# A change to a kernel

A Trainium2 kernel in raw Bass. Each change is traced through the code before it is run; then its result is given, and at the end why.

## The inputs

From the reference program:

~~~python
D_MODEL = 1024
BATCH = 1
SEQ = 128
DEPTH = 4
DEC_BATCH = 1
DEC_SEQ = 256
PAST_LEN = 128
GRID_W = 64
N_MIXERS = 3
N_GMLP_LAYERS = (DEPTH + 2) // 3
N_SSD_LAYERS = (DEPTH + 1) // 3
N_HGRN_LAYERS = DEPTH // 3
ALPHA = (2.0 * DEPTH) ** 0.25
BETA = (8.0 * DEPTH) ** -0.25
LN_EPS = 1e-5
GMLP_CHUNK = 128
GMLP_WIDTH = 2 * D_MODEL
GMLP_GROUPS = 8
GMLP_GROUP_DIM = GMLP_WIDTH // GMLP_GROUPS
SSD_INNER = 2 * D_MODEL
SSD_HEADDIM = 64
SSD_HEADS = SSD_INNER // SSD_HEADDIM
SSD_GROUPS = 4
SSD_STATE = 128
SSD_CONV = 3
SSD_CHUNK = 128
SSD_CONV_DIM = SSD_INNER + 2 * SSD_GROUPS * SSD_STATE
SSD_IN_DIM = SSD_INNER + SSD_CONV_DIM + 2 * SSD_HEADS
HGRN_HEADS = 8
HGRN_KDIM = 128
HGRN_VDIM = D_MODEL // HGRN_HEADS
HGRN_KW = HGRN_HEADS * HGRN_KDIM
HGRN_VW = HGRN_HEADS * HGRN_VDIM
HGRN_CHUNK = 64
HGRN_IN_DIM = 3 * HGRN_KW + 2 * HGRN_VW
N_EXPERTS = 16
N_EXPERT_GROUPS = 4
EXPERTS_PER_GROUP = N_EXPERTS // N_EXPERT_GROUPS
TOP_K = 2
D_EXPERT = 256
~~~

The reference program's inputs, by name, type and shape:

~~~text
x_prompt: float32 [1, 128, 1024]
x_sample: float32 [1, 256, 1024]
state_ssd: float32 [1, 1, 2, 32, 64, 128]
state_hgrn: float32 [1, 1, 2, 8, 128, 128]
c: float32 [1, 1024]
c_ctx: float32 [1024]
w_mod: float32 [4, 1024, 6144]
b_mod: float32 [4, 6144]
ln_g: float32 [4, 2, 1024]
ln_b: float32 [4, 2, 1024]
gmlp_w_in: float32 [2, 1024, 4096]
gmlp_ln_g: float32 [2, 2048]
gmlp_ln_b: float32 [2, 2048]
gmlp_w_s: float32 [2, 8, 128, 128]
gmlp_b_s: float32 [2, 8, 128]
gmlp_w_out: float32 [2, 2048, 1024]
ssd_w_in: float32 [1, 1024, 5184]
ssd_conv_w: float32 [1, 3, 3072]
ssd_conv_b: float32 [1, 3072]
ssd_dt_bias: float32 [1, 2, 32]
ssd_a_log: float32 [1, 2, 32]
ssd_d_skip: float32 [1, 32]
ssd_norm_g: float32 [1, 2048]
ssd_w_out: float32 [1, 2048, 1024]
hgrn_w_in: float32 [1, 1024, 5120]
hgrn_lb_logits: float32 [4, 2, 1024]
hgrn_norm_g: float32 [1, 128]
hgrn_w_out: float32 [1, 1024, 1024]
moe_w_router: float32 [1024, 16]
moe_b_router: float32 [16]
moe_w_gu: float32 [4, 16, 1024, 512]
moe_w_down: float32 [4, 16, 256, 1024]
~~~

## The kernel

This version passes the check below. Parts that the changes do not touch are left out, as marked.

~~~python
import math
from contextlib import ExitStack
import concourse.bass as bass
import numpy as np
from concourse import mybir
F32 = mybir.dt.float32
F32R = mybir.dt.float32r
U32 = mybir.dt.uint32
I32 = mybir.dt.int32
BF16 = mybir.dt.bfloat16
ALU = mybir.AluOpType
ACT = mybir.ActivationFunctionType
AX = mybir.AxisListType
P = 128
D = 1024
KD = D // P
LC, LS = 128, 256
T = LC + LS
NT = T // P
DEPTH = 4
# ... lines 21 to 26 left out
SH, SP_, SG_, SN = 32, 64, 4, 128
SI = SH * SP_
SSD_IN = 2 * SI + 2 * SG_ * SN + 2 * SH
HH = 8
LEVELS = 7
# ... lines 32 to 62 left out
        for _ in range(n):
# ... lines 64 to 88 left out
        for what, _ in moe_order(l):
# ... lines 90 to 92 left out
    slots, fills, before, held, count, narrow, i = [], [], [], {}, [0] * RING, 0, 0
# ... lines 94 to 117 left out
def trunk(nc, A, O):
# ... lines 119 to 122 left out
    nth = [0]
# ... lines 124 to 129 left out
    with ctx:
# ... lines 131 to 155 left out
        ident = fixed("ident", [P, P])
# ... lines 157 to 163 left out
        def ar(name, shape, dt=F32, kb=0.0):
            return at(name, shape, dt, AR + int(kb * KB))
        def yr(name, shape, dt=F32, kb=0.0):
            assert kb * KB + 4 * int(np.prod(shape[1:])) <= 12 * KB, name
            return at(name, shape, dt, yoff + int(kb * KB))
# ... lines 169 to 233 left out
        ctm = ar("ctm", [P, 2, T + 4], F32, 82)
        szt = ar("szt", [P, 2, T], F32, 78)
        sgy = ar("sgy", [P, 2, T], F32, 81)
        ssq = ar("ssq", [P, 2, T], F32, 84)
        srr = ar("srr", [P, T], F32, 87)
        sout = ar("sout", [P, 2, T], F32, 0)
        s0 = yr("s0", [P, 2, 512], F32, 0)
        s1 = yr("s1", [P, 2, 512], F32, 4)
        xdd = yr("xdd", [P, 2, 512], F32, 8)
        dtw = ar("dtw", [P, 6, NT * 64], F32, 82)
        hq = ar("hq", [P, HH, T], F32, 0)
        hk = ar("hk", [P, 2, HH, T], F32, 12)
        hoh = ar("hoh", [P, HH, T], F32R, 12)
# ... lines 247 to 252 stand in the diff
        hs0 = yr("hs0", [P, 2, HH, P], F32, 0)
        hqe = yr("hqe", [P, 2, LS], F32, 8)
        hkh = ar("hkh", [P, 2, P], F32, 82)
        hkt = ar("hkt", [P, 2, P], F32, 83)
        hs1 = ar("hs1", [P, 2, P], F32, 84)
        hsto = [ar("hsto0", [P, P], F32, 75.5), yr("hsto1", [P, P], F32, 11.5)]
        hmask = ar("hmask", [P, T], F32, 86)
        lbt2 = ar("lbt", [P, 96], F32, 75.5)
        hed = ar("hed", [P, 2], F32, 85)
        hon = ar("hon", [P, 2, T], F32, 80)
        hrt = ar("hrt", [P, NT, HH], F32, 83)
        hrr = ar("hrr", [P, NT, HH], F32, 83.25)
        ps = ctx.enter_context(nc.psum_tensor("ps", [P, 8, 512], F32))
        def bank(b):
            return ps[:, b, 0:T]
        raw_in = [sem(f"raw_in{i}") for i in range(RING)]
        hst_out = [sem(f"hst_out{d}") for d in range(2)]
        names = """cols_in x_in consts_set hi_ready lo_ready sub_done w_sub wq_ready mac_step mod_summed mod_read cond_ready
# ... lines 271 to 277 left out
            xdd_ready st_done s1_ready stout_read seg_done seg_ready exp_ready ce_exp ce_ready w_ready ydone y_read
            z_act gz_ready gy_ready gsq_ready syh_ready syl_ready rms_done rms_std
            hgrn_in q_evac f_act k_ready f_ln scan_ready vi_evac u_sub u_exp uw_ready lv_done lv_read
            kh_exp kh_ready khT_done khT_read hst_done hs1_ready qe_exp qe_ready o_done o_read
            hms_done hstd rr_ready bc_done g_evac hg_act gated hon_ready hoh_ready hol_ready hmask_set conv_pad st_out edec_ready lb_act lb_vec""".split()
        S = {n: sem(n) for n in names}
# ... lines 284 to 287 left out
        def _(sp):
            def load(c, src):
                p = held_before[c]
                if p is None:
                    if slot_of[c] >= RAW:
                        sp.wait_ge(S["sub_done"], nth[2 * c])
                elif chunk_rows[p] > 0:
                    sp.wait_ge(S["sub_done"], nth[2 * p] + 2)
                elif chunk_rows[p] == 0:
# ... lines 297 to 299 left out
                fill(c, src)
            def fill(c, src):
                dst = ring[:, slot_of[c], :].rearrange("p (k n) -> p k n", k=src.shape[1])
                sp.dma_start(dst, src).then_inc(raw_in[slot_of[c]], 16)
# ... lines 304 to 318 left out
            for j in range(START_MODS):
                load_mod(0, j)
                if j == 3:
                    sp.dma_start(x[:, :, :], A["x_t"]).then_inc(S["x_in"], 16)
                    sp.dma_start(h32[:, :, 0:LS], A["pos_t"]).then_inc(S["x_in"], 16)
                    sp.dma_start(ident[:, :], A["masks"][:, 0:P]).then_inc(S["x_in"], 16)
                    sp.dma_start(le0[:, :], A["masks"][:, P:2 * P]).then_inc(S["const_in"], 16)
                    sp.dma_start(wrt[:, :, :], A["w_router"].rearrange("(k p) e -> p k e", p=P)).then_inc(S["router_in"], 16)
            for l in range(DEPTH):
# ... lines 328 to 363 left out
                else:
# ... lines 365 to 367 left out
                    sp.dma_start(lvl[:, :, :], A["levels"]).then_inc(S["hgrn_in"], 16)
                    sp.dma_start(hs0[:, :, :, :], A["s_hgrn"]).then_inc(S["hgrn_in"], 16)
# ... lines 370 to 392 left out
            sp.dma_start(O["y_t"], x[:, :, :]).then_inc(S["out_done"], 16)
            sp.wait_ge(S["out_done"], 16)
            sp.wait_ge(S["st_out"], 16 * 2 * SG_)
            for d in range(2):
                sp.wait_ge(hst_out[d], 16 * HH)
        def sb(name, j=0):
            part = places[name]
            return 2 * part[j // 2] + j % 2 if j < 2 * len(part) else 2 * part[-1] + 2 + j - 2 * len(part)
        def end_of_experts(l):
            return 2 * places[l, "D"][-1] + 2
        STATES = ((0, 0), (0, 1), (1, 0), (2, 1))
# ... lines 404 to 408 left out
        def toks(t):
            return slice(t * P, (t + 1) * P)
        def act_ssd(act, l, feed):
            for j in range(24):
                s = sb((l, "xs"), j)
                if j == 0:
                    feed(sb((l, "dt")) + 3)
                    act.wait_ge(S["dt_vec"], 1)
                    act.activation(dtw[:, 2, :], dtw[:, 1, :], ACT.Exp).then_inc(S["dt_act"], 1)
                    act.activation(ea[:, :], c_("alog", 0, 64), ACT.Exp).then_inc(S["dt_act"], 1)
# ... lines 419 to 421 left out
                    act.activation(dend[:, :, :], dend[:, :, :], ACT.Exp).then_inc(S["dt_act"], 1)
                    act.activation(edec[:, :, :], ps[:, 5, 0:NT * 64].rearrange("p (t h) -> p t h", t=NT),
                                   ACT.Exp).then_inc(S["dt_act"], 1)
                    act.wait_ge(S["conv_pad"], 1)
                feed(s + 3)
                act.wait_ge(S["sub_done"], nth[s] + 1)
# ... lines 428 to 430 left out
                act.activation(stg[:, j % 2, LC + 3:T + 3], ps[:, j % 4, LC:T], ACT.Copy).then_inc(S["stage_ready"], 1)
                for i in ([j - 1] if j else []) + ([23] if j == 23 else []):
# ... lines 433 to 435 left out
                    act.activation(dst[:, LC:T], ctm[:, i % 2, LC + 2:T + 2], ACT.Silu).then_inc(S["xbc_ready"], 1)
            feed(sb((l, "z")) + 3)
            for n in range(15):
# ... lines 439 to 441 left out
                act.activation(dst, ps[:, 4 + n % 4, :], ACT.Copy).then_inc(S["xpose_read"], 1)
            for g in range(SG_):
                act.wait_ge(S["cb_done"], g + 1)
                act.activation(cb[:, :, :].rearrange("p t n -> p (t n)"), bank(6 + g % 2), ACT.Copy).then_inc(S["cb_read"], 1)
                for d in range(2):
                    act.wait_ge(S["st_done"], 4 * g + d + 1)
                    act.activation(sce[0][:, d, :, :].rearrange("p a b -> p (a b)"), ps[:, 4 + d, :], ACT.Copy).then_inc(S["stout_read"], 1)
                    act.wait_ge(S["stout_read"], 2 * g + d + 1)
                    act.dma_start(O["n_ssd"][d][:, g * 512:(g + 1) * 512],
                                  sce[0][:, d, :, :].rearrange("p a b -> p (a b)")).then_inc(S["st_out"], 16)
                for u in range(6 * g, 6 * g + 6):
                    t = (u % 6) // 2
                    act.wait_ge(S["seg_ready"], u + 1)
                    act.activation(se[u % 2][:, :, :, :], se[u % 2][:, :, :, :], ACT.Exp).then_inc(S["exp_ready"], 1)
                    if t:
# ... lines 457 to 462 left out
                        act.activation(sce[u % 2][:, :, :, :].rearrange("p d r n -> p d (r n)"),
                                       ps[:, 2 * (u % 2):2 * (u % 2) + 2, :], ACT.Exp).then_inc(S["ce_exp"], 1)
                    if z_of(u) is not None:
                        feed(sb((l, "z"), z_of(u)) + 3)
                    if z_pair(u) is not None:
                        act.wait_ge(S["sub_done"], nth[sb((l, "z"), z_pair(u) + 1)] + 1)
                        act.activation(ps[:, 4:6, 0:T], ps[:, 4:6, 0:T], ACT.Silu).then_inc(S["z_act"], 2)
            for j in range(17):
                if j % 2 == 0 and j < 8:
                    feed(sb((l, "z"), SCAN_Z + j // 2) + 3)
                if j % 2 == 0 and 2 <= j < 10:
                    f = SCAN_Z + j // 2 - 1
                    act.wait_ge(S["sub_done"], nth[sb((l, "z"), f)] + 1)
                    if f >= SCAN_Z + 2:
                        act.wait_ge(S["gz_ready"], f - 1)
                    act.activation(szt[:, f % 2, :], bank(f % 4), ACT.Silu).then_inc(S["z_act"], 1)
                if j:
# ... lines 480 to 484 left out
                    act.activation(syh[:, j - 1, :], sgy[:, (j - 1) % 2, :], ACT.Copy).then_inc(S["syh_ready"], 1)
# ... lines 486 to 507 left out
        def pe_ssd(pe, l, claim, release, full, by_token, out_tiles):
# ... lines 509 to 543 left out
            for n in range(15):
# ... lines 545 to 547 left out
                for i in range(4):
                    src = xs[:, 4 * g + i, toks(t)] if g < 4 else bc[:, i, toks(t)]
# ... lines 550 to 562 left out
            for g in range(SG_):
# ... lines 564 to 580 left out
                for u in range(6 * g, 6 * g + 6):
# ... lines 582 to 591 left out
                    for r in range(4):
                        o = ps[64 * (r % 2):64 * (r % 2) + 64, 6 + u % 2, (r // 2) * P:(r // 2 + 1) * P]
                        hc = slice((4 * q + r) * SP_, (4 * q + r + 1) * SP_)
# ... lines 595 to 599 left out
                    if z_of(u) is not None:
                        f = z_of(u)
                        s = sb((l, "z"), f)
                        pe.wait_ge(S["lo_ready"], nth[s] + 1)
# ... lines 604 to 612 left out
            for j in range(16):
                if j % 2 == 0 and j < 8:
                    f = SCAN_Z + j // 2
                    s = sb((l, "z"), f)
                    pe.wait_ge(S["lo_ready"], nth[s] + 1)
# ... lines 618 to 624 left out
        def dve_ssd(dve, l, link, start_residual, residual, out_chunk_mods, mod_take):
            w3 = lambda n: dtw[:, n, :].rearrange("p (t h) -> p t h", t=NT)
            dve.wait_ge(S["sub_done"], nth[sb((l, "dt"))] + 2)
# ... lines 628 to 646 left out
            dve.tensor_tensor(dend[:, :, :].rearrange("p t h -> p (t h)"), ps[:, 5, 0:NT * 64],
                              acs[:, :, :].rearrange("p t h -> p (t h)"), ALU.subtract).then_inc(S["dt_vec"], 1)
# ... lines 649 to 681 left out
            for g in range(SG_):
# ... lines 683 to 697 left out
                for u in range(6 * g, 6 * g + 6):
# ... lines 699 to 713 left out
                    dve.tensor_tensor(swt[:, :, :], e[:, 0, :, :], cb[:, t, :].unsqueeze(1).to_broadcast([P, 4, P]),
# ... lines 715 to 737 left out
            for m in range(KD):
                out_chunk_mods(l, m, 1)
                dve.wait_ge(S["sub_done"], nth[sb((l, "out"), 2 * m + 1)] + 1)
                link(dve.tensor_tensor(sout[:, m % 2, :], bank(m % 4), srr[:, :], ALU.mult))
# ... lines 742 to 744 left out
        def act_hgrn(act, l, feed):
            feed(sb((l, "q")) + 3)
            act.wait_ge(S["lb_vec"], 1)
            act.activation(lbt2[:, 0:64], lbt2[:, 0:64], ACT.Exp).then_inc(S["lb_act"], 1)
            for j in range(8):
                s = sb((l, "q"), j)
                feed(s + 3)
                act.wait_ge(S["sub_done"], nth[s] + 1)
                act.activation(hq[:, j, :], bank(j % 4), ACT.Copy).then_inc(S["q_evac"], 1)
            for j in range(16):
                s = sb((l, "f"), j)
                feed(s + 3)
                act.wait_ge(S["sub_done"], nth[s] + 1)
                act.activation(hk[:, j // 8, j % 8, :], bank(j % 4), ACT.Sigmoid).then_inc(S["f_act"], 1)
            for c in range(4):
                s = sb((l, "i"), 2 * c)
                feed(s + 3)
                act.wait_ge(S["sub_done"], nth[s] + 2)
                for t in range(NT):
                    ins = act.activation(hv[:, t, c * 256:(c + 1) * 256], ps[:, 3 * (c % 2) + t, 0:256], ACT.Copy)
                ins.then_inc(S["vi_evac"], 1)
                if c < 2:
                    act.wait_ge(S["k_ready"], 8 * (c + 1))
                    act.activation(hf[:, c, :, :], hf[:, c, :, :], ACT.Ln).then_inc(S["f_ln"], 1)
            feed(sb((l, "g")) + 3)
            def head_over(h):
# ... lines 771 to 810 stand in the diff
            act.wait_ge(S["hms_done"], 1)
            act.activation(hrt[:, :, :], ps[:, 2, SUM_COL:SUM_COL + NT * HH].rearrange("p (t h) -> p t h", h=HH), ACT.Sqrt, bias=eps[:, 0:1],
                           scale=1.0 / P).then_inc(S["hstd"], 1)
            act.wait_ge(S["sub_done"], nth[sb((l, "g"), HH - 1)] + 1)
            act.activation(hf[:, 0, HH - 1, :], bank(GATE_BANK), ACT.Silu).then_inc(S["hg_act"], 1)
            for d in range(2):
                act.wait_ge(hst_out[d], 16 * HH)
            for j in range(HH):
                act.wait_ge(S["hon_ready"], j + 1)
                act.activation(hoh[:, j, :], hon[:, j % 2, :], ACT.Copy).then_inc(S["hoh_ready"], 1)
            feed(sb((l, "out")) + 3)
            for m in range(8):
                feed(sb((l, "out"), m + 1) + 3)
        GATE_BANK, SUM_COL = 3, 400
# ... lines 825 to 836 stand in the diff
            pool.memset(hmask[:, :].rearrange("p (t n) -> p t n", t=NT)[:, :, 0:1], 0.0).then_inc(S["hmask_set"], 1)
# ... lines 838 to 860 stand in the diff
                pool.tensor_tensor(hol[:, j, :], hon[:, j % 2, :], hoh[:, j, :].bitcast(F32), ALU.subtract).then_inc(S["hol_ready"], 1)
        def pe_hgrn(pe, l, claim, release, full, by_token, out_tiles, mod_sum, product):
            for part, n, name in (("q", 8, "q_evac"), ("f", 16, "f_act")):
                for j in range(n):
                    s = sb((l, part), j)
                    pe.wait_ge(S["lo_ready"], nth[s] + 1)
                    claim(j % 4, name, j + 1)
                    full(s, bank(j % 4), hh, hl, arrives=("hl_ready", 8 * l) if part == "q" and j == 0 else None)
                    if part == "f" and j == 2 * MOD_GROUP:
                        mod_sum(6 * l + 5)
            for c in range(4):
                s = sb((l, "i"), 2 * c)
                pe.wait_ge(S["lo_ready"], nth[s] + 2)
# ... lines 874 to 883 left out
            def gate_step(h, k):
                s = sb((l, "g"), h)
                if k == 0:
                    pe.wait_ge(S["lo_ready"], nth[s] + 1)
                    if h:
                        pe.wait_ge(S["g_evac"], h)
                w = slice(k * P, (k + 1) * P)
                ins = product(bank(GATE_BANK), whi[:, nth[s] % SPL, w], wlo[:, nth[s] % SPL, w], hh[:, k, :], hl[:, k, :], k == 0, k == KD - 1)
                if k == KD - 1:
                    ins.then_inc(S["sub_done"], 1)
            def square_sums(h):
                pe.wait_ge(S["o_read"], h + 1)
                for t in range(NT):
                    c = SUM_COL + t * HH + h
# ... lines 898 to 941 stand in the diff
                    if t:
# ... lines 943 to 948 stand in the diff
                release[b] = (S[v[0]], v[1])
            pe.wait_ge(S["rr_ready"], 1)
            for h in range(HH):
                claim(h % 4, "hon_ready", h + 1)
                for t in range(NT):
                    ins = pe.matmul(ps[:, h % 4, toks(t)], hrr[:, t, h:h + 1].to_broadcast([P, P]), ident[:, :], start=True, stop=True)
                ins.then_inc(S["bc_done"], 1)
            out_tiles(l, hoh, hol, 1, "hol_ready", 0)
        def dve_hgrn(dve, l, link, start_residual, residual, out_chunk_mods, mod_take, mod_chunk):
# ... lines 958 to 962 left out
            link(dve.tensor_tensor(lbt2[:, 0:64].rearrange("p (i c) -> p i c", i=DEPTH), c_("lbl", 0, 64).rearrange("p (i c) -> p i c", i=DEPTH),
                                   e(4).unsqueeze(1).to_broadcast([P, DEPTH, 16]), ALU.subtract))
# ... lines 965 to 972 left out
            link(dve.tensor_tensor(e(4), e(4), e(0), ALU.subtract))
            link(dve.tensor_scalar(e(5), e(4), -1.0, 1.0, ALU.mult, ALU.add))
            for j in range(16):
# ... lines 976 to 980 left out
                f, k = hf[:, j // 8, j % 8, :], hk[:, j // 8, j % 8, :]
                link(dve.tensor_scalar(f, k, e(5)[:, j:j + 1], e(4)[:, j:j + 1], ALU.mult, ALU.add))
                dve.tensor_scalar(k, f, -1.0, 1.0, ALU.mult, ALU.add).then_inc(S["k_ready"], 1)
            dve.wait_ge(S["hmask_set"], 2)
            for j in range(16):
                dve.wait_ge(S["f_ln"], j // 8 + 1)
                f = hf[:, j // 8, j % 8, :]
                f = f[:, ::-1] if j >= 8 else f
                dve.tensor_tensor_scan(f, hmask[:, :], f, 0.0, ALU.mult, ALU.add).then_inc(S["scan_ready"], 1)
# ... lines 990 to 1049 stand in the diff
                    dve.reciprocal(hrr[:, :, :], hrt[:, :, :]).then_inc(S["rr_ready"], 1)
                dve.wait_ge(S["hg_act"], j + 1)
                dve.wait_ge(S["o_read"], j + 1)
                dve.tensor_tensor(hq[:, j, :], hq[:, j, :], hf[:, 0, j, :], ALU.mult).then_inc(S["gated"], 1)
            for j in range(HH):
                dve.wait_ge(S["gated"], j + 1)
                dve.wait_ge(S["bc_done"], j + 1)
                if j >= 2:
                    dve.wait_ge(S["hol_ready"], j - 1)
                dve.scalar_tensor_tensor(out=hon[:, j % 2, :], in0=hq[:, j, :], scalar=c_("hng", 0), in1=bank(j % 4), op0=ALU.mult,
# ... lines 1060 to 1062 left out
            for m in range(KD):
                out_chunk_mods(l, m, 2)
                dve.wait_ge(S["sub_done"], nth[sb((l, "out"), m)] + 1)
                residual(l, m, bank(m % 4), 16)
                for group in sums_after(l, m):
                    mod_take(group)
        def split_waits(eng, n):
            c = order_of[n] // 2
            chunk_in(eng, c)
            if n >= SPL:
                eng.wait_ge(S["sub_done"], n - SPL + 1)
            for l in range(DEPTH - 1):
                if n == nth[end_of_experts(l)]:
# ... lines 1076 to 1083 left out
        def split_sub(w, s0):
            return w[:, nth[s0] % SPL, :].rearrange("p (k n) -> p k n", k=min(chunk_rows[s0 // 2], KD))
# ... lines 1086 to 1093 left out
        def _(act):
            chain = Chain(act, S["act_step"])
            fed = [0]
            def high(n):
                s0 = order_of[n]
                split_waits(act, n)
                act.activation(split_sub(whi, s0), raw_sub(s0), ACT.Copy).then_inc(S["hi_ready"], 1)
            def feed(upto):
                first = min(upto - SPL + 1, NSUB)
                while fed[0] <= min(nth[first] + SPL - 1, nth[NSUB] - 1) and order_of[fed[0]] // 2 < first // 2 + RAW:
                    high(fed[0])
                    fed[0] += 1
            def layer_norm(q, last=False):
# ... lines 1107 to 1110 left out
                act.activation(std[:, :], bank(5), ACT.Sqrt, bias=eps[:, 0:1]).then_inc(S["std_ready"], 1)
                l, w = q // 2, q % 2
                for k in range(KD):
                    act.wait_ge(S["norm_ready"], 8 * q + k + 1)
                    act.activation(x[:, k, :], y[:, k, :], ACT.Identity, scale=c_("lng", (2 * l + w) * 8 + k),
                                   bias=c_("lnb", (2 * l + w) * 8 + k)).then_inc(S["x_ready"], 1)
                    if w and not last:
                        act.wait_ge(S["h32_ready"], 8 * (q + 1) + k + 1)
                        act.activation(hh[:, k, :], h32[:, k, :], ACT.Copy).then_inc(S["hh_ready"], 1)
            def gmlp(l):
                u = l // 3
                for c in range(8):
                    s = sb((l, "v"), 2 * c)
                    feed(s + 3)
                    act.wait_ge(S["sub_done"], nth[s] + 2)
# ... lines 1126 to 1128 left out
                for t in range(NT):
                    act.wait_ge(S["gstat_done"], 3 * u + t + 1)
                    act.activation(grs[:, t, 0:1], gmv[:, t, 1:2], ACT.Sqrt, bias=eps[:, 0:1]).then_inc(S["gstd_done"], 1)
                def product_high(j):
                    act.wait_ge(S["s32_ready"], 16 * u + j + 1)
                    act.activation(gsh[:, j, :], gs32[:, j % 2, :], ACT.Copy).then_inc(S["sh_ready"], 1)
                for j in range(16):
                    s = sb((l, "u"), j)
                    feed(s + 3)
                    act.wait_ge(S["sub_done"], nth[s] + 1)
                    if j >= 4:
                        act.wait_ge(S["s32_ready"], 16 * u + j - 3)
                    act.activation(gu[:, j % 4, :], bank(j % 4), ACT.Gelu).then_inc(S["u_evac"], 1)
# ... lines 1142 to 1148 left out
            def experts(l):
                n0 = STEPS * l
                def tokens_high(i):
                    act.wait_ge(S["tok_done"], 6 * l + i + 1)
                    act.activation(thi[:, i % NT, (i // NT) * 512:(i // NT) * 512 + 512], ps[:, i % 4, :], ACT.Copy).then_inc(S["thi_ready"], 1)
                def hidden_over(s):
# ... lines 1155 to 1157 left out
                    act.activation(hidt[:, s % 2, :, :].rearrange("p a n -> p (a n)"), ps[:, 2, (s % 2) * DE:(s % 2 + 1) * DE],
                                   ACT.Copy).then_inc(S["hidt_ready"], 1)
                def window_high(w):
                    act.wait_ge(S["moe_used"], used[places[l, "D"][EG * w + EG - 1]])
                    for h in range(2):
                        act.activation(ohi[:, w, 512 * h:512 * h + 512], ps[:, OUT_BANKS[w % 2][h], :], ACT.Copy).then_inc(S["ohi_ready"], 1)
# ... lines 1164 to 1169 left out
                for k in range(KD):
                    act.wait_ge(S["gather_done"], 16 * l + 2 * k + 1)
                    act.activation(xg[:, 0:NG, k, :], ps[:, 2 * (k % 2), :].rearrange("p (w n) -> p w n", n=P), ACT.Copy).then_inc(S["xg_ready"], 1)
                    act.wait_ge(S["gather_done"], 16 * l + 2 * k + 2)
                    act.activation(xg[:, NG:NW, k, :], ps[:, 2 * (k % 2) + 1, 0:(NW - NG) * P].rearrange("p (w n) -> p w n", n=P),
                                   ACT.Copy).then_inc(S["xg_ready"], 1)
# ... lines 1176 to 1188 left out
            for k in range(KD):
                act.wait_ge(S["h32_ready"], k + 1)
                act.activation(hh[:, k, :], h32[:, k, :], ACT.Copy).then_inc(S["hh_ready"], 1)
# ... lines 1192 to 1205 left out
        def _(pool):
            chain = Chain(pool, S["pool_step"])
            fed = [0]
            def low(n):
                s0 = order_of[n]
                pool.wait_ge(S["hi_ready"], n + 1)
                pool.tensor_tensor(split_sub(wlo, s0), raw_sub(s0), split_sub(whi, s0).bitcast(F32),
                                   ALU.subtract).then_inc(S["lo_ready"], 1)
# ... lines 1214 to 1218 left out
            def hidden_low(n):
                for k in range(KD):
                    pool.wait_ge(S["hh_ready"], 8 * n + k + 1)
                    pool.tensor_tensor(hl[:, k, :], h32[:, k, :], hh[:, k, :].bitcast(F32),
                                       ALU.subtract).then_inc(S["hl_ready"], 1)
            def gmlp(l):
                u = l // 3
                for j in range(16):
                    feed(min(sb((l, "u"), j) + 6, sb((l, "u"), 15) + 3))
                    pool.wait_ge(S["sh_ready"], 16 * u + j + 1)
                    pool.tensor_tensor(gsl[:, j, :], gs32[:, j % 2, :], gsh[:, j, :].bitcast(F32),
                                       ALU.subtract).then_inc(S["sl_ready"], 1)
            def experts(l):
                pool.wait_ge(S["sub_done"], nth[2 * places[l, "out"][-1] + 2])
# ... lines 1233 to 1245 left out
            pool.tensor_tensor(below[:, :], le0[:, :], ident[:, :], ALU.subtract).then_inc(S["below_set"], 1)
# ... lines 1247 to 1259 left out
        def _(pe):
# ... lines 1261 to 1269 left out
            def full(s0, out, rhi, rlo, k0=0, first=True, last=True, arrives=None):
# ... lines 1271 to 1276 left out
                ins.then_inc(S["sub_done"], 1)
# ... lines 1278 to 1484 left out
        def _(dve):
# ... lines 1486 to 1594 left out
                    dve.wait_ge(S["sub_done"], nth[sb((l, "out"), 2 * m + 1)] + 1)
# ... lines 1596 to 1724 left out
            for l in range(DEPTH):
# ... lines 1726 to 1731 left out
                more = l + 1 < DEPTH
# ... lines 1733 to 1753 left out
    ar, ac = r[:, None] * freq[None, :], col[:, None] * freq[None, :]
    pos = np.concatenate([np.sin(ar), np.cos(ar), np.sin(ac), np.cos(ac)], -1).astype(np.float32)
    return np.ascontiguousarray(pos.T.reshape(KD, P, LS).transpose(1, 0, 2))
def kernel(**inputs):
# ... lines 1758 to 1788 left out
    O = {k: nc.dram_tensor("o_" + k, s, F32, kind="ExternalOutput").ap() for k, s in outs.items()}
# ... lines 1790 to 1796 left out
~~~

## The check

Each version is built for the chip and then run in the instruction-level simulator with its race detector on. The run must end, and the outputs must be finite and agree with the reference within bounds. A version can fail by a data race, a semaphore race, a deadlock, NaN or inf, wrong values, a read of memory that it has not written, or a refusal by the build. The simulator fills memory that was never written with NaN and refuses most reads of bytes that still belong to an earlier tile.

## Change 1, to the kernel above

~~~diff
--- before.py
+++ after.py
@@ -247,6 +247,11 @@
         hol = ar("hol", [P, HH, T], F32R, 24)
         hf = ar("hf", [P, 2, HH, T], F32, 36)
         hv = ar("hv", [P, NT, D], F32, 60)
+        span = HH * T
+        hkd = [ar(f"hkd{j}", [P, 2, span + (1 << j)], F32, 12) for j in range(LEVELS)]
+        hfd = [ar(f"hfd{j}", [P, 2, span + (1 << j)], F32, 36) for j in range(LEVELS)]
+        hfw = [[ar(f"hfw{j}_{i}", [P, 2, span - (1 << j)], F32, 36 + i * max(8, 2 << j) / 256) for j in range(LEVELS)] for i in range(2)]
+        hfr = ar("hfr", [P, 2, span + 1], F32, 36)
         lvl = ar("lvl", [P, LEVELS, P], U32, 72)
         uws = [ar("uw0", [P, 2, T], F32, 76), ar("uw1", [P, 2, T], F32, 79), ar("uw2", [P, 2, T], F32, 85.75)]
         att = yr("att", [P, T], F32, 10)
@@ -771,40 +776,55 @@
                 act.wait_ge(S["o_done"], h + 1)
                 act.activation(hq[:, h, :], bank(2), ACT.Copy)
                 act.activation(hk[:, 1, h, :], bank(2), ACT.Square).then_inc(S["o_read"], 1)
-            for h in range(HH):
-                for j, (t, d) in enumerate(STATES):
-                    n = 4 * h + j
-                    act.wait_ge(S["scan_ready"], 8 + h + 1)
-                    if n >= 2:
-                        act.wait_ge(S["khT_done"], n - 1)
-                    last = t * P + (P - 1 if d == 0 else 0)
-                    act.activation(hkh[:, n % 2, :], hf[:, d, h, toks(t)], ACT.Exp, scale=-1.0,
-                                   bias=hf[:, d, h, last:last + 1]).then_inc(S["kh_exp"], 1)
-                if h:
-                    head_over(h - 1)
-                    act.wait_ge(S["sub_done"], nth[sb((l, "g"), h - 1)] + 1)
-                    act.activation(hf[:, 0, h - 1, :], bank(GATE_BANK), ACT.Copy).then_inc(S["g_evac"], 1)
-                act.activation(hqe[:, :, :], hf[:, :, h, LC:T], ACT.Exp).then_inc(S["qe_exp"], 1)
+            def key_decay(h, i):
+                n, (t, d) = 4 * h + i, STATES[i]
+                act.wait_ge(S["scan_ready"], 8 + h + 1)
+                if n >= 2:
+                    act.wait_ge(S["khT_done"], n - 1)
+                last = t * P + (P - 1 if d == 0 else 0)
+                act.activation(hkh[:, n % 2, :], hf[:, d, h, toks(t)], ACT.Exp, scale=-1.0,
+                               bias=hf[:, d, h, last:last + 1]).then_inc(S["kh_exp"], 1)
+            def state_decay(h):
                 for j in (2, 3):
                     t, d = STATES[j]
                     last = t * P + (P - 1 if d == 0 else 0)
                     if h:
                         act.wait_ge(S["hs1_ready"], 2 * h)
                     act.activation(hed[:, d:d + 1], hf[:, d, h, last:last + 1], ACT.Exp).then_inc(S["edec_ready"], 1)
-                for j in range(2):
-                    act.wait_ge(S["hst_done"], 4 * h + j + 1)
-                    if h:
-                        act.wait_ge(hst_out[j], 16 * h)
-                    act.activation(hsto[j][:, :], ps[:, 6 + j, 0:P], ACT.Copy).then_inc(S["stout_read"], 1)
-                    act.wait_ge(S["stout_read"], 2 * SG_ + 2 * h + j + 1)
-                    act.dma_start(O["n_hgrn"][:, j, h, :], hsto[j][:, :]).then_inc(hst_out[j], 16)
+            def state_out(h, j):
+                act.wait_ge(S["hst_done"], 4 * h + j + 1)
+                if h:
+                    act.wait_ge(hst_out[j], 16 * h)
+                act.activation(hsto[j][:, :], ps[:, 6 + j, 0:P], ACT.Copy).then_inc(S["stout_read"], 1)
+                act.wait_ge(S["stout_read"], 2 * SG_ + 2 * h + j + 1)
+                act.dma_start(O["n_hgrn"][:, j, h, :], hsto[j][:, :]).then_inc(hst_out[j], 16)
+            for i in range(4):
+                key_decay(0, i)
+            state_out(0, 0)
+            state_out(0, 1)
+            for h in range(HH):
+                more = h + 1 < HH
                 for j in range(LEVELS):
                     n = LEVELS * h + j
                     act.wait_ge(S["u_sub"], n + 1)
                     act.wait_ge(S["w_sub"], n + 1)
-                    act.activation(uw_at(h, j + 1)[:, :, :], uw_at(h, j + 1)[:, :, :], ACT.Exp).then_inc(S["u_exp"], 1)
+                    uw = uw_slot(HL * h + j + 1)
+                    act.activation(uw[:, :, :], uw[:, :, :], ACT.Exp).then_inc(S["u_exp"], 1)
+                    if j == 0:
+                        if h:
+                            act.wait_ge(S["sub_done"], nth[sb((l, "g"), h - 1)] + 1)
+                            act.activation(hf[:, 0, h - 1, :], bank(GATE_BANK), ACT.Copy).then_inc(S["g_evac"], 1)
+                        state_decay(h)
+                    if j < 4 and more:
+                        key_decay(h + 1, j)
+                    if j == 2:
+                        if h:
+                            head_over(h - 1)
+                        act.activation(hqe[:, :, :], hf[:, :, h, LC:T], ACT.Exp).then_inc(S["qe_exp"], 1)
                     if h and j == 4:
                         feed(sb((l, "g"), h) + 3)
+                    if j >= 5 and more:
+                        state_out(h + 1, j - 5)
             for j in range(HH - 1):
                 act.activation(hf[:, 0, j, :], hf[:, 0, j, :], ACT.Silu).then_inc(S["hg_act"], 1)
             head_over(HH - 1)
@@ -825,12 +845,20 @@
         OUT_BANKS = ((4, 5), (6, 3))
         def halves(a, j):
             return a.rearrange("p (b two n) -> p b two n", two=2, n=1 << j)
-        def uw_at(h, j):
-            return uws[((LEVELS + 1) * h + j) % 3]
-        def borders(h, j):
-            hw, nb = 1 << j, T // (2 << j)
-            F, G = halves(hf[:, 0, h, :], j), halves(hf[:, 1, h, :], j)
-            return F, G, F[:, :, 0, hw - 1:hw].to_broadcast([P, nb, hw]), G[:, :, 1, 0:1].to_broadcast([P, nb, hw])
+        def paired(a, h, j):
+            return a[j][:, :, h * T:(h + 1) * T].rearrange("p two (b x) -> p b two x", x=2 << j)[:, :, :, 0:1 << j]
+        def crossed(h, j):
+            i, hw = h // (HH // 2), 1 << j
+            x0 = h * T + hw - i * max(8, 2 * hw)
+            return hfw[i][j][:, ::-1, x0:x0 + T].rearrange("p two (b x) -> p b two x", x=2 * hw)[:, :, :, 0:hw]
+        def border(h, j, rev=False):
+            a = hfr[:, ::-1, :] if rev else hfr[:, :, :]
+            a = a[:, :, h * T + (1 << j) - 1:(h + 1) * T:2 << j].rearrange("p two b -> p b two")
+            return a.unsqueeze(3).to_broadcast([P, T // (2 << j), 2, 1 << j])
+        HL = LEVELS + 1
+        NS = HH * HL
+        def uw_slot(n):
+            return uws[n % 3]
         def pool_hgrn(pool, l, feed):
             pool.memset(hmask[:, :], 1.0).then_inc(S["hmask_set"], 1)
             pool.wait_ge(S["hmask_set"], 1)
@@ -838,23 +866,26 @@
             feed(sb((l, "g")) + 3)
             pool.wait_ge(S["scan_ready"], 16)
             pool.wait_ge(S["q_evac"], 8)
-            for h in range(HH):
-                pool.wait_ge(S["qe_exp"], h + 1)
-                pool.tensor_tensor(hqe[:, :, :], hqe[:, :, :], hq[:, h, LC:T].unsqueeze(1).to_broadcast([P, 2, LS]),
-                                   ALU.mult).then_inc(S["qe_ready"], 1)
-                for j in range(LEVELS + 1):
-                    if j < LEVELS:
-                        F, G, rf, rg = borders(h, j)
-                        W = halves(uw_at(h, j + 1)[:, 1, :], j)
-                        if (LEVELS + 1) * h + j >= 2:
-                            pool.wait_ge(S["lv_done"], (LEVELS + 1) * h + j - 1)
-                        pool.tensor_tensor(W[:, :, 1, :], F[:, :, 1, :], rf, ALU.subtract)
-                        pool.tensor_tensor(W[:, :, 0, :], G[:, :, 0, :], rg, ALU.subtract).then_inc(S["w_sub"], 1)
-                    if j:
-                        pool.wait_ge(S["u_exp"], LEVELS * h + j)
-                        W = uw_at(h, j)[:, 1, :]
-                        pool.tensor_tensor(W, W, hq[:, h, :], ALU.mult).then_inc(S["wq_ready"], 1)
-                if h:
+            def decay(n):
+                h, j = divmod(n, LEVELS)
+                g = HL * h + j + 1
+                if g >= 3:
+                    pool.wait_ge(S["lv_done"], g - 2)
+                out = uw_slot(g)[:, 1, :].rearrange("p (b two x) -> p b two x", two=2, x=1 << j)
+                pool.tensor_tensor(out, crossed(h, j), border(h, j, True), ALU.subtract).then_inc(S["w_sub"], 1)
+            decay(0)
+            for n in range(LEVELS * HH):
+                h, j = divmod(n, LEVELS)
+                if n + 1 < LEVELS * HH:
+                    decay(n + 1)
+                pool.wait_ge(S["u_exp"], n + 1)
+                W = uw_slot(HL * h + j + 1)[:, 1, :]
+                pool.tensor_tensor(W, W, hq[:, h, :], ALU.mult).then_inc(S["wq_ready"], 1)
+                if j == 4:
+                    pool.wait_ge(S["qe_exp"], h + 1)
+                    pool.tensor_tensor(hqe[:, :, :], hqe[:, :, :], hq[:, h, LC:T].unsqueeze(1).to_broadcast([P, 2, LS]),
+                                       ALU.mult).then_inc(S["qe_ready"], 1)
+                if h and j == LEVELS - 1:
                     feed(sb((l, "g"), h) + 3)
             for j in range(8):
                 pool.wait_ge(S["hoh_ready"], j + 1)
@@ -898,44 +929,28 @@
                     ins = pe.matmul(ps[:, 2, c:c + 1], hk[:, 1, h, toks(t)], ones[:, 0:1], start=True, stop=True)
                 if h == HH - 1:
                     ins.then_inc(S["hms_done"], 1)
-            for h in range(HH):
-                hc = slice(h * P, (h + 1) * P)
-                def state(j):
-                    n, (t, d) = 4 * h + j, STATES[j]
-                    pe.wait_ge(S["khT_read"], n + 1)
-                    if j >= 2:
-                        pe.wait_ge(S["stout_read"], 2 * SG_ + 2 * h + j - 1)
-                    elif h:
-                        pe.wait_ge(S["hs1_ready"], 2 * h - 1 + j)
-                    pe.matmul(ps[:, 6 + n % 2, 0:P], hkt[:, n % 2, :], hv[:, t, hc], start=True, stop=True).then_inc(S["hst_done"], 1)
-                for j in range(4):
-                    n = 4 * h + j
-                    pe.wait_ge(S["kh_ready"], n + 1)
-                    if n >= 2:
-                        pe.wait_ge(S["khT_read"], n - 1)
-                    pe.transpose(ps[:, 4 + n % 2, 0:P], hkh[:, n % 2, :], ident[:, :]).then_inc(S["khT_done"], 1)
-                    if j:
-                        state(j - 1)
-                state(3)
-                if h:
-                    square_sums(h - 1)
-                for j in range(LEVELS + 1):
-                    n = (LEVELS + 1) * h + j
-                    pe.wait_ge(S["uw_ready"], n + 1)
-                    if j:
-                        pe.wait_ge(S["wq_ready"], LEVELS * h + j)
-                    if n >= 2:
-                        pe.wait_ge(S["lv_read"], n - 1)
-                    for t in range(NT):
-                        rhs = uw_at(h, j)[:, 1, toks(t)] if j else hq[:, h, toks(t)]
-                        ins = pe.matmul(ps[:, n % 2, toks(t)], uw_at(h, j)[:, 0, toks(t)], rhs, start=True, stop=True)
-                    ins.then_inc(S["lv_done"], 1)
-                    gate_step(h, j)
-                pe.wait_ge(S["lv_read"], (LEVELS + 1) * (h + 1))
+            def turn(h, i):
+                n = 4 * h + i
+                pe.wait_ge(S["kh_ready"], n + 1)
+                if n >= 2:
+                    pe.wait_ge(S["khT_read"], n - 1)
+                pe.transpose(ps[:, 4 + n % 2, 0:P], hkh[:, n % 2, :], ident[:, :]).then_inc(S["khT_done"], 1)
+            def state(h, i):
+                n, (t, d) = 4 * h + i, STATES[i]
+                pe.wait_ge(S["khT_read"], n + 1)
+                if i >= 2:
+                    pe.wait_ge(S["stout_read"], 2 * SG_ + 2 * h + i - 1)
+                elif h:
+                    pe.wait_ge(S["hs1_ready"], 2 * h - 1 + i)
+                pe.matmul(ps[:, 6 + n % 2, 0:P], hkt[:, n % 2, :], hv[:, t, h * P:(h + 1) * P], start=True,
+                          stop=True).then_inc(S["hst_done"], 1)
+            def output(h):
+                pe.wait_ge(S["lv_read"], HL * (h + 1))
                 pe.wait_ge(S["qe_ready"], h + 1)
                 pe.wait_ge(S["hs1_ready"], 2 * h + 2)
                 if h:
                     pe.wait_ge(S["o_read"], h)
+                hc = slice(h * P, (h + 1) * P)
                 for t in range(NT):
                     o = ps[:, 2, toks(t)]
                     ins = pe.matmul(o, hv[:, t, hc], att[:, toks(t)], start=True, stop=(t == 0))
@@ -943,6 +958,36 @@
                         pe.matmul(o, hs0[:, 0, h, :] if t == 1 else hs1[:, 0, :], hqe[:, 0, toks(t - 1)], start=False, stop=False)
                         ins = pe.matmul(o, hs1[:, 1, :] if t == 1 else hs0[:, 1, h, :], hqe[:, 1, toks(t - 1)], start=False, stop=True)
                 ins.then_inc(S["o_done"], 1)
+            for i in range(4):
+                turn(0, i)
+                if i:
+                    state(0, i - 1)
+            state(0, 3)
+            for n in range(NS):
+                h, j = divmod(n, HL)
+                pe.wait_ge(S["uw_ready"], n + 1)
+                if j:
+                    pe.wait_ge(S["wq_ready"], LEVELS * h + j)
+                if n >= 2:
+                    pe.wait_ge(S["lv_read"], n - 1)
+                for t in range(NT):
+                    rhs = uw_slot(n)[:, 1, toks(t)] if j else hq[:, h, toks(t)]
+                    ins = pe.matmul(ps[:, n % 2, toks(t)], uw_slot(n)[:, 0, toks(t)], rhs, start=True, stop=True)
+                ins.then_inc(S["lv_done"], 1)
+                if j == 0 and h:
+                    state(h, 3)
+                    output(h - 1)
+                gate_step(h, j)
+                if j == 4 and h:
+                    square_sums(h - 1)
+                if h + 1 < HH:
+                    if 2 <= j <= 5:
+                        turn(h + 1, j - 2)
+                    if 4 <= j <= 5:
+                        state(h + 1, j - 4)
+                    if j == 7:
+                        state(h + 1, 2)
+            output(HH - 1)
             square_sums(HH - 1)
             for b, v in ((0, ("lv_read", 64)), (1, ("lv_read", 64)), (2, ("hstd", 1)), (3, ("hg_act", HH)),
                          (4, ("khT_read", 32)), (5, ("khT_read", 32)), (6, ("hs1_ready", 16)), (7, ("hs1_ready", 16))):
@@ -990,60 +1035,72 @@
             dve.wait_ge(S["scan_ready"], 16)
             dve.wait_ge(S["hgrn_in"], 32)
             dve.wait_ge(S["q_evac"], 8)
-            for h in range(HH):
-                for j in range(4):
-                    n, (t, d) = 4 * h + j, STATES[j]
-                    dve.wait_ge(S["kh_exp"], n + 1)
-                    dve.tensor_tensor(hkh[:, n % 2, :], hkh[:, n % 2, :], hk[:, d, h, toks(t)], ALU.mult).then_inc(S["kh_ready"], 1)
-                    dve.wait_ge(S["khT_done"], n + 1)
-                    if n >= 2:
-                        dve.wait_ge(S["hst_done"], n - 1)
-                    dve.tensor_copy(hkt[:, n % 2, :], ps[:, 4 + n % 2, 0:P]).then_inc(S["khT_read"], 1)
-                if h:
-                    dve.wait_ge(S["o_done"], h)
-                for j in (2, 3):
-                    t, d = STATES[j]
-                    last = t * P + (P - 1 if d == 0 else 0)
-                    dve.wait_ge(S["edec_ready"], 2 * h + j - 1)
-                    dve.wait_ge(S["hst_done"], 4 * h + j + 1)
-                    dve.scalar_tensor_tensor(out=hs1[:, d, :], in0=hs0[:, d, h, :], scalar=hed[:, d:d + 1], in1=ps[:, 6 + j % 2, 0:P],
-                                             op0=ALU.mult, op1=ALU.add).then_inc(S["hs1_ready"], 1)
-                kf, kb = hk[:, 0, h, :], hk[:, 1, h, :]
-                def differences(j):
-                    F, G, rf, rg = borders(h, j)
-                    U = halves(uw_at(h, j + 1)[:, 0, :], j)
-                    if (LEVELS + 1) * h + j >= 2:
-                        dve.wait_ge(S["lv_done"], (LEVELS + 1) * h + j - 1)
-                    dve.tensor_tensor(U[:, :, 0, :], rf, F[:, :, 0, :], ALU.subtract)
-                    dve.tensor_tensor(U[:, :, 1, :], rg, G[:, :, 1, :], ALU.subtract).then_inc(S["u_sub"], 1)
-                def keys(j):
-                    n = LEVELS * h + j
-                    U = uw_at(h, j + 1)[:, 0, :]
-                    dve.wait_ge(S["u_exp"], n + 1)
-                    dve.tensor_tensor(halves(U, j)[:, :, 0, :], halves(U, j)[:, :, 0, :], halves(kf, j)[:, :, 0, :], ALU.mult)
-                    dve.tensor_tensor(halves(U, j)[:, :, 1, :], halves(U, j)[:, :, 1, :], halves(kb, j)[:, :, 1, :],
-                                      ALU.mult).then_inc(S["uw_ready"], 1)
-                a3 = att[:, :].rearrange("p (t n) -> p t n", t=NT)
-                def pick(j):
-                    n = (LEVELS + 1) * h + j
-                    dve.wait_ge(S["lv_done"], n + 1)
-                    dve.wait_ge(S["lv_read"], n)
-                    src = bank(n % 2).rearrange("p (t n) -> p t n", t=NT)
-                    if j == 0:
-                        ins = dve.tensor_tensor(a3, src, ident[:, :].unsqueeze(1).to_broadcast([P, NT, P]), ALU.mult)
-                    else:
-                        ins = dve.copy_predicated(a3, lvl[:, j - 1, :].unsqueeze(1).to_broadcast([P, NT, P]), src)
-                    ins.then_inc(S["lv_read"], 1)
-                if h:
-                    dve.wait_ge(S["lv_done"], (LEVELS + 1) * h)
-                dve.tensor_tensor(uw_at(h, 0)[:, 0, :], kf, kb, ALU.add).then_inc(S["uw_ready"], 1)
-                differences(0)
-                for j in range(LEVELS):
-                    if j + 1 < LEVELS:
-                        differences(j + 1)
-                    keys(j)
-                    pick(j)
-                pick(LEVELS)
+            def key(h, i):
+                n, (t, d) = 4 * h + i, STATES[i]
+                dve.wait_ge(S["kh_exp"], n + 1)
+                dve.tensor_tensor(hkh[:, n % 2, :], hkh[:, n % 2, :], hk[:, d, h, toks(t)], ALU.mult).then_inc(S["kh_ready"], 1)
+            def key_turned(h, i):
+                n = 4 * h + i
+                dve.wait_ge(S["khT_done"], n + 1)
+                if n >= 2:
+                    dve.wait_ge(S["hst_done"], n - 1)
+                dve.tensor_copy(hkt[:, n % 2, :], ps[:, 4 + n % 2, 0:P]).then_inc(S["khT_read"], 1)
+            def carry(h, i):
+                t, d = STATES[i]
+                dve.wait_ge(S["edec_ready"], 2 * h + i - 1)
+                dve.wait_ge(S["hst_done"], 4 * h + i + 1)
+                dve.scalar_tensor_tensor(out=hs1[:, d, :], in0=hs0[:, d, h, :], scalar=hed[:, d:d + 1], in1=ps[:, 6 + i % 2, 0:P],
+                                         op0=ALU.mult, op1=ALU.add).then_inc(S["hs1_ready"], 1)
+            def produce(g):
+                h, j = divmod(g, HL)
+                if j:
+                    if g >= 3:
+                        dve.wait_ge(S["lv_done"], g - 2)
+                    out = uw_slot(g)[:, 0, :].rearrange("p (b two x) -> p b two x", two=2, x=1 << (j - 1))
+                    dve.tensor_tensor(out, border(h, j - 1), paired(hfd, h, j - 1), ALU.subtract).then_inc(S["u_sub"], 1)
+            def complete(g):
+                h, j = divmod(g, HL)
+                out = uw_slot(g)[:, 0, :]
+                if j:
+                    dve.wait_ge(S["u_exp"], LEVELS * h + j)
+                    out = out.rearrange("p (b two x) -> p b two x", two=2, x=1 << (j - 1))
+                    dve.tensor_tensor(out, out, paired(hkd, h, j - 1), ALU.mult).then_inc(S["uw_ready"], 1)
+                else:
+                    if g >= 3:
+                        dve.wait_ge(S["lv_done"], g - 2)
+                    dve.tensor_tensor(out, hk[:, 0, h, :], hk[:, 1, h, :], ALU.add).then_inc(S["uw_ready"], 1)
+            a3 = att[:, :].rearrange("p (t n) -> p t n", t=NT)
+            def pick(g):
+                h, j = divmod(g, HL)
+                dve.wait_ge(S["lv_done"], g + 1)
+                dve.wait_ge(S["lv_read"], g)
+                src = bank(g % 2).rearrange("p (t n) -> p t n", t=NT)
+                if j == 0:
+                    if h:
+                        dve.wait_ge(S["o_done"], h)
+                    ins = dve.tensor_tensor(a3, src, ident[:, :].unsqueeze(1).to_broadcast([P, NT, P]), ALU.mult)
+                else:
+                    ins = dve.copy_predicated(a3, lvl[:, j - 1, :].unsqueeze(1).to_broadcast([P, NT, P]), src)
+                ins.then_inc(S["lv_read"], 1)
+            for i in range(4):
+                key(0, i)
+                key_turned(0, i)
+            produce(1)
+            complete(0)
+            for g in range(NS):
+                h, j = divmod(g, HL)
+                if g + 2 < NS:
+                    produce(g + 2)
+                if g + 1 < NS:
+                    complete(g + 1)
+                if j in (1, 2):
+                    carry(h, j + 1)
+                if h + 1 < HH:
+                    if 3 <= j <= 6:
+                        key_turned(h + 1, j - 3)
+                    if 1 <= j <= 4:
+                        key(h + 1, j - 1)
+                pick(g)
             for j in range(HH):
                 if j == HH - 1:
                     dve.wait_ge(S["hstd"], 1)
~~~

### Trace

1. Hunks in order.
 - Aliases `hkd`, `hfd`, `hfw`, `hfr` are added over `hk` (AR+12 KB) and `hf` (AR+36 KB).
 - ACT: key decays, gate copy, `hed`, `hqe`, `hsto` and the state stores move into the level loop, the key decays, `hsto` and the state stores one head ahead.
 - Helpers: `uw_at`/`borders` give way to `paired`, `crossed`, `border`, `uw_slot`.
 - Pool: one subtract per level, with `decay(n + 1)` ahead of the multiply.
 - PE: `turn` and states 0 to 2 of head h+1 run inside head h; `state(h,3)` and `output(h-1)` run at level 0 of head h; banks 0-7.
 - DVE: `produce`, `complete`, `pick`, `carry`, `key`, `key_turned` are interleaved over g = 0..63.

2. Do the aliases address the right bytes? span = 3072. `hkd[j]` has row length span+hw, so row 1, element h*T+b*2hw+x is flat span+h*T+hw+b*2hw+x: the backward direction, second half. Row 0 is the forward direction, first half. For h=7 the last element is flat 2*span-1, inside `hk`. The declared tail of `hkd6` past 36 KB is never addressed. `hfd` behaves alike.

3. `crossed`, with M = max(8, 2hw): the base is shifted i*M elements, since i*M/256 KB is 4*i*M bytes, and rows are span-hw long. Reversed row two=0 is flat i*M + span-hw + h*T+hw-i*M = span+h*T, which is G first half. Row two=1 is flat h*T+hw, which is F second half. Bounds: h=3, j=6 ends at 1536+64 ≤ 3008; h=7, j=6 has x0+T = 3072+64-128 = 3008, exactly the row length. This closes by arithmetic.

4. `border`: row length span+1, start h*T+hw-1, step 2hw. Row 0 is F[hw-1]; row 1 is flat span+h*T+hw, which is G at the start of the second half. For hw=64 the indices 63, 191, 319 give 3 = T/128. `rev` swaps them: W half 0 = G-rg and half 1 = F-rf; U = rf-F, rg-G. These equal the old formulas. The `hfr` tail, 8 bytes into `hv`, is not addressed.

5. Legality: each operand is one partition dim plus b, two, x, three free dims, and the Trainium skill gives tensor_tensor three 3-D patterns and operands up to four step/count pairs. Steps of 0 and -1 fit that form. All Pool operands are SBUF, partition 0. No new bytes are reserved outside the old regions.

6. Slots: g=0→0, 1→1, 2→2, and g=3→0 with `lv_done >= 1`. In general `g - 2` means level g-3 is finished. `lv_done` comes after `uw_ready` and `wq_ready`, so both halves are free. At g=63 the wait is 61. `complete` for j=0 also carries this wait. Produce indices 1..63 with j nonzero give 56 `u_sub`; `uw_ready` totals 64.

7. Prelude deadlock? ACT `key_decay(0,2)` needs `khT_done` 1, which needs DVE `key(0,0)` and PE `turn(0,0)`, neither behind ACT. PE `state(0,2)` needs `stout_read` 8+1 from `state_out(0,0)`, whose `hst_done` 1 comes earlier. `key_turned(0,3)` needs `hst_done` 2, from `state(0,1)`. The chain advances.

8. Head 0 levels. ACT j=2 does `key_decay(1,2)`, which needs `khT_done` 5: PE turn(1,0) at n=2, needing `uw_ready` 3 (DVE g=1, `u_exp` 2), `wq_ready` 2 and `kh_ready` 5 (DVE g=1, `kh_exp` 5 from ACT j=0). ACT already posted `u_exp` 3. At j=3 it needs `khT_done` 6: turn(1,1) at n=3, with `key(1,1)` from g=2. turn(1,2) at n=4 needs `khT_read` 5, from DVE g=3. `key_turned(1,2)` at g=5 needs `hst_done` 5, from state(1,0) at n=4. `state_out(1,0)` at j=5 and (1,1) at j=6 have `hst_done` 5 and 6. state(1,2) at n=7 needs `stout_read` 11, posted at ACT j=5. No cycle.

9. Head boundary, g=8h. PE `state(h,3)` needs `khT_read` 4h+4 (DVE 8h-2) and `stout_read` 8+2h+2 (ACT j=6). `output(h-1)` needs `lv_read` 8h (pick at DVE 8h-1), `qe_ready` h (Pool j=4) and `hs1_ready` 2h (DVE, previous j=2). Could `gate_step(h,0)` hang on `g_evac` h? ACT posts it after `u_exp` 7h+1, whose `u_sub` comes at DVE g=8h-1 and `w_sub` at Pool (h-1,6) waiting `lv_done` 8h-1, all before PE reaches 8h. The gate sum was finished at n=8h-1. Closed. Last head: state(7,3) is at n=56, carries at g=57 and 58, then `output(7)` and `square_sums(7)`; totals 32 `khT_read`, 16 `hs1_ready`, 64 `lv_read` match the release table.

10. Removed waits. The old DVE `o_done` wait protected `hs1` and `att`. Now `pick(8h)` waits `o_done >= h`, and `carry(h,2)` follows at g=8h+1, so the PE reads of `hs1` are done. `hqe` is rewritten only after `head_over(h-1)` waited `o_done` h on the same ACT queue.

11. Does the gate copy into `hf[:, 0, h-1]` hit late readers? It follows `u_sub` and `w_sub` of 7h+1, covering both engines' reads of head h-1; ACT's own `hqe`, key and state decays of h-1 are covered by Pool's wait on `qe_exp` h, which comes before that `w_sub`. `head_over(h-1)` writes `hq` and `hk[:, 1, h-1]` after `o_done`, which required `lv_read` 8h and `qe_ready` h, so the Pool and DVE readers have finished. Head h's patterns interleave but share no byte with it.

12. Banks. 0/1: `lv_read >= n-1` before rewrite. 2: `o_read` before the next output and before sums. 3: `g_evac`. 4/5: `khT_read` n-1. 6: state(h+1,0) waits `hs1_ready` 2h+1; 7: 2h+2; states 2 and 3 wait `stout_read`. Sums at columns 400-423 are single start/stop products between closed groups, and the skill says clearing bits keeps data.

13. `hkh`, `hkt`, `hed`: rewritten after `khT_done` n-1, `hst_done` n-1 and `hs1_ready` 2h. The in-place DVE and Pool multiplies of the level loop wait on ACT's `u_exp`, `kh_exp` or `qe_exp`, so no same-engine read follows its own unsignalled write. `hsto` waits `hst_out` 16h.

14. Feeds: ACT at j=4, Pool at j=6, after the ACT feed; the waits concern finished gate subs. The ring helper lines are partly left out, but these positions stay inside the same head.

15. No fault stands. The riskiest access is the shifted `crossed` view with reuse of `hf` under the gate copy; `x0 = h * T + hw - i * max(8, 2 * hw)` and the `w_sub` wait close it. What remains is how the builder takes reversed and overlapping views. A pass is forecast.

Verdict before the run: it passes the check (chance of passing: 84 in 100).

### Result

The version read memory that it had not written, or went out of bounds.

~~~text
RuntimeError: Attempt to read data for sbuf tensor hfw0_0_161 (id: 119) accessed memory that's potentially conflicting with
  - hf_145 (line 140, 
~~~

## Trying a fix

The message refuses a read through `hfw0_0_161` (id 119) of bytes that conflict with `hf_145`. `hfw0_0` is the entry i=0, j=0 of `hfw`, and Pool first reads it in `decay(0)`, through `crossed(0, 0)`. The scan wrote those bytes through `hf`, so the address arithmetic can be right and the read still names a tensor that never wrote them. The added `hfw` line set it off. `hfd` and `hfr` over `hf`, and `hkd` over `hk`, make the same slip. A repair must write and read through one tensor without losing the merged patterns. `hk` ends at 12 + 24 = 36 KB, where `hf` begins, so one flat tensor of 4 * 3072 elements can hold both. It also gives the longer rows room, which `hf` alone lacks.

~~~diff
--- before.py
+++ after.py
@@ -243,14 +243,11 @@
         dtw = ar("dtw", [P, 6, NT * 64], F32, 82)
         hq = ar("hq", [P, HH, T], F32, 0)
-        hk = ar("hk", [P, 2, HH, T], F32, 12)
+        span = HH * T
+        hkf = ar("hkf", [P, 4 * span], F32, 12)
+        hk = hkf[:, 0:2 * span].rearrange("p (d h t) -> p d h t", d=2, h=HH)
         hoh = ar("hoh", [P, HH, T], F32R, 12)
         hol = ar("hol", [P, HH, T], F32R, 24)
-        hf = ar("hf", [P, 2, HH, T], F32, 36)
+        hf = hkf[:, 2 * span:4 * span].rearrange("p (d h t) -> p d h t", d=2, h=HH)
         hv = ar("hv", [P, NT, D], F32, 60)
-        span = HH * T
-        hkd = [ar(f"hkd{j}", [P, 2, span + (1 << j)], F32, 12) for j in range(LEVELS)]
-        hfd = [ar(f"hfd{j}", [P, 2, span + (1 << j)], F32, 36) for j in range(LEVELS)]
-        hfw = [[ar(f"hfw{j}_{i}", [P, 2, span - (1 << j)], F32, 36 + i * max(8, 2 << j) / 256) for j in range(LEVELS)] for i in range(2)]
-        hfr = ar("hfr", [P, 2, span + 1], F32, 36)
         lvl = ar("lvl", [P, LEVELS, P], U32, 72)
         uws = [ar("uw0", [P, 2, T], F32, 76), ar("uw1", [P, 2, T], F32, 79), ar("uw2", [P, 2, T], F32, 85.75)]
@@ -846,13 +843,18 @@
         def halves(a, j):
             return a.rearrange("p (b two n) -> p b two n", two=2, n=1 << j)
-        def paired(a, h, j):
-            return a[j][:, :, h * T:(h + 1) * T].rearrange("p two (b x) -> p b two x", x=2 << j)[:, :, :, 0:1 << j]
+        def paired(i, h, j):
+            hw = 1 << j
+            s, x0 = 2 * i * (span - hw), h * T + i * hw
+            a = hkf[:, s:s + 2 * (span + hw)].rearrange("p (two y) -> p two y", two=2)
+            return a[:, :, x0:x0 + T].rearrange("p two (b x) -> p b two x", x=2 * hw)[:, :, :, i * hw:(i + 1) * hw]
         def crossed(h, j):
             i, hw = h // (HH // 2), 1 << j
-            x0 = h * T + hw - i * max(8, 2 * hw)
-            return hfw[i][j][:, ::-1, x0:x0 + T].rearrange("p two (b x) -> p b two x", x=2 * hw)[:, :, :, 0:hw]
+            s, x0 = 2 * span + 2 * hw * i, h * T + hw - 2 * hw * i
+            a = hkf[:, s:s + 2 * (span - hw)].rearrange("p (two y) -> p two y", two=2)
+            return a[:, ::-1, x0:x0 + T].rearrange("p two (b x) -> p b two x", x=2 * hw)[:, :, :, 0:hw]
         def border(h, j, rev=False):
-            a = hfr[:, ::-1, :] if rev else hfr[:, :, :]
-            a = a[:, :, h * T + (1 << j) - 1:(h + 1) * T:2 << j].rearrange("p two b -> p b two")
+            a = hkf[:, 2 * span - 2:4 * span].rearrange("p (two y) -> p two y", two=2)
+            a = a[:, ::-1, :] if rev else a
+            a = a[:, :, h * T + (1 << j) + 1:(h + 1) * T - (1 << j) + 2:2 << j].rearrange("p two b -> p b two")
             return a.unsqueeze(3).to_broadcast([P, T // (2 << j), 2, 1 << j])
         HL = LEVELS + 1
@@ -1058,5 +1060,5 @@
                         dve.wait_ge(S["lv_done"], g - 2)
                     out = uw_slot(g)[:, 0, :].rearrange("p (b two x) -> p b two x", two=2, x=1 << (j - 1))
-                    dve.tensor_tensor(out, border(h, j - 1), paired(hfd, h, j - 1), ALU.subtract).then_inc(S["u_sub"], 1)
+                    dve.tensor_tensor(out, border(h, j - 1), paired(1, h, j - 1), ALU.subtract).then_inc(S["u_sub"], 1)
             def complete(g):
                 h, j = divmod(g, HL)
@@ -1065,5 +1067,5 @@
                     dve.wait_ge(S["u_exp"], LEVELS * h + j)
                     out = out.rearrange("p (b two x) -> p b two x", two=2, x=1 << (j - 1))
-                    dve.tensor_tensor(out, out, paired(hkd, h, j - 1), ALU.mult).then_inc(S["uw_ready"], 1)
+                    dve.tensor_tensor(out, out, paired(0, h, j - 1), ALU.mult).then_inc(S["uw_ready"], 1)
                 else:
                     if g >= 3:
~~~

Every access to `hk` and `hf` now names `hkf`, so no read crosses tensors. The shifted windows end at or before 4 * span, and at h=7, j=6 the slices end at 3136 of 3136 (`paired`) and 3008 of 3008 (`crossed`). No space is added. The risks are a left-out use that needs `hk` or `hf` as a tensor and not a view, and a detector that judges interleaved heads by enclosing range. The reordered waits have also not yet run. A pass is likelier than not. Chance of passing: 72 in 100.

The patched version passed the check.

The run confirms that the shifted windows over `hkf` are accepted, that the reordered waits end without a race, and that the outputs agree; it was not run on a chip. The patch quiets the check: the same bytes are read under the same waits, now through the tensor that wrote them. Nothing of the change is given up. `hkd`, `hfd` and `hfr` went with `hfw`, though no run tested their replacements alone.

## Why change 1 failed

The deciding rule comes from the check's text: most reads of bytes that still belong to another tensor are refused. No printed instruction writes through any of the added names.

Before the change, `borders` and the key products took slices of `hf` and `hk` themselves, so writer and reader shared one tensor and the rule was met.

The alias arithmetic gives the intended addresses and `scan_ready` orders writes before reads, so by the code only the checker objects. No run on a chip is shown.

The trace in hindsight. Steps 2 to 4 went wrong by what they left out. They asked "Do the aliases address the right bytes?" and closed with "This closes by arithmetic". The arithmetic recounts correctly, and the patched version reaches the same addresses. But it was assumed that correct addresses make a legal read. Who wrote the bytes under the name being read was never asked.

Step 15's "No fault stands" was false. It did call the shifted `crossed` view the riskiest access, which is the tensor that failed, but closed it with `x0` and the `w_sub` wait. Its remaining doubt, "how the builder takes reversed and overlapping views", came near: a read through an overlapping tensor that never wrote the bytes was the fault, though the message comes from a read and not from the build. Reversed views stay in the patched version, which passed.

Step 5's sentence "No new bytes are reserved outside the old regions" holds only if `hv` is counted among those regions: the declared tails of `hkd6`, `hfd6` and `hfr` run past the old `hk` and `hf`, as steps 2 and 4 themselves noted for two of them. The slot, semaphore and bank reasoning of steps 6 to 13 met no objection when the patched version ran with the same waits.

To carry over. When a change adds a second tensor over live bytes to obtain another access pattern, look for a write under that same name before its first read. Correct addresses and waits do not satisfy this simulator's ownership check.
